# A change to a kernel

A Trainium2 kernel in raw Bass. Each change is traced through the code before it is run; then its result is given, and at the end why.

## The inputs

From the reference program:

~~~python
D_MODEL = 1024
BATCH = 1
SEQ = 128
DEPTH = 1
DEC_BATCH = 1
DEC_SEQ = 512
PAST_LEN = 128
GRID_W = 64
N_DIFF_HEADS = 4
DIFF_HEAD_DIM = 64
ATT_WIDTH = N_DIFF_HEADS * 2 * DIFF_HEAD_DIM
N_FOURIER_GROUPS = 4
FOURIER_GROUP_DIM = 128
FOURIER_WIDTH = N_FOURIER_GROUPS * FOURIER_GROUP_DIM
MIX_WIDTH = ATT_WIDTH + FOURIER_WIDTH
IN_WIDTH = 3 * ATT_WIDTH + FOURIER_WIDTH
ROPE_BASE = 10000.0
Q_BLOCK = 128
N_PEER_HEADS = 8
PEER_KEY_DIM = 256
N_KEYS = 128
N_EXPERTS = N_KEYS * N_KEYS
PEER_TOPK = 16
TOKEN_BLOCK = 128
EPS = 1e-6
kernel_name = "hybrid_diffattn_fnet_peer_dit_step"
_drawn_inputs = setup_inputs
def setup_inputs(seed: int = 0) -> dict:
    key = jax.random.key(seed)
    ks = jax.random.split(key, 24)
    f32 = jnp.float32
    nrm = lambda k, shp, sc: jax.random.normal(k, shp, f32) * sc
    D = D_MODEL
    cshape = (DEC_BATCH, DEPTH, PAST_LEN, N_DIFF_HEADS, 2 * DIFF_HEAD_DIM)
    return {
        "x_prompt": nrm(ks[0], (BATCH, SEQ, D), 1.0),
        "x_sample": nrm(ks[1], (DEC_BATCH, DEC_SEQ, D), 1.0),
        "cache_k": nrm(ks[2], cshape, 1.0),
        "cache_v": nrm(ks[3], cshape, 1.0),
        "c": nrm(ks[4], (DEC_BATCH, D), 1.0),
        "c_ctx": nrm(ks[5], (D,), 1.0),
        "w_mod": nrm(ks[6], (DEPTH, D, 6 * D), D ** -0.5),
        "b_mod": nrm(ks[7], (DEPTH, 6 * D), 0.01),
        "norm1_g": 1.0 + nrm(ks[8], (DEPTH, D), 0.05),
        "w_in": nrm(ks[9], (DEPTH, D, IN_WIDTH), D ** -0.5),
        "lam_q1": nrm(ks[10], (DEPTH, DIFF_HEAD_DIM), 0.1),
        "lam_k1": nrm(ks[11], (DEPTH, DIFF_HEAD_DIM), 0.1),
        "lam_q2": nrm(ks[12], (DEPTH, DIFF_HEAD_DIM), 0.1),
        "lam_k2": nrm(ks[13], (DEPTH, DIFF_HEAD_DIM), 0.1),
        "subln_g": 1.0 + nrm(ks[14], (DEPTH, 2 * DIFF_HEAD_DIM), 0.05),
        "w_fourier": nrm(ks[15], (DEPTH, N_FOURIER_GROUPS, FOURIER_GROUP_DIM, FOURIER_GROUP_DIM), FOURIER_GROUP_DIM ** -0.5),
        "w_out": nrm(ks[16], (DEPTH, MIX_WIDTH, D), MIX_WIDTH ** -0.5),
        "norm2_g": 1.0 + nrm(ks[17], (DEPTH, D), 0.05),
        "w_query": nrm(ks[18], (DEPTH, D, N_PEER_HEADS * PEER_KEY_DIM), D ** -0.5),
        "sub_keys": nrm(ks[19], (DEPTH, N_PEER_HEADS, 2, N_KEYS, PEER_KEY_DIM // 2), (PEER_KEY_DIM // 2) ** -0.5),
        "expert_u": nrm(ks[20], (DEPTH, N_EXPERTS, D), D ** -0.5),
        "expert_v": nrm(ks[21], (DEPTH, N_EXPERTS, D), 0.5),
        "final_g": 1.0 + nrm(ks[22], (D,), 0.05),
    }
def setup_inputs(seed=0):
    import zlib
    import numpy as np
    out = dict(_drawn_inputs(seed))
    spreads = {}
    factors = {'lam_q1': 5.712}
    for name, (base, spread) in spreads.items():
        noise = np.random.default_rng([zlib.crc32(name.encode()), seed]).standard_normal(out[name].shape)
        drawn = base * np.exp(spread * noise) if base else spread * noise
        out[name] = __import__('jax').numpy.asarray(drawn.astype(out[name].dtype))
    for name, factor in factors.items():
        out[name] = (out[name] * factor).astype(out[name].dtype)
    return out
~~~

## The kernel

This version passes the check below. Parts that the changes do not touch are left out, as marked.

~~~python
import math
from contextlib import ExitStack
import numpy as np
import concourse.bass as bass
from concourse import mybir
ds = bass.ds
P = 128
D = 1024
KD = D // P
NBLK = 5
NSMP = 4
H = 4
DH = 64
NC = 512
# ... lines 15 to 18 left out
PH = 8
TOPK = 16
NKEY = 128
SLOTS = PH * TOPK
LAM_INIT = 0.8 - 0.6 * math.exp(-0.3 * 0)
EPS = 1e-6
NEG = -3.0e38
WRING = 3
NB1 = NKEY
GRP = 4
NGRP = NB1 // GRP
TS = NSMP * P
ROWS = 8
RR = 4
# ... lines 33 to 38 stand in the diff
    jobs += [(("hT", b, half), "act") for b in range(NBLK) for half in range(2)]
    for c in ("k", "q"):
        for b in range(NBLK):
            jobs.append((("z", c, b), "act" if b == 0 else "dve"))
            if b >= 1:
                jobs.append((("headT", c, b - 1), "act"))
        jobs.append((("headT", c, NBLK - 1), "act"))
    jobs += [(("z", c, b), "act") for c in ("v", "f") for b in range(NBLK)]
    jobs += [(("fold", 0), "act"), (("fold", 1), "dve")]
    units = [(s, g) for s in range(2) for g in range(4)]
    for i, u in enumerate(units):
        jobs += [(("fcos",) + u, "act"), (("fsin",) + u, "dve")]
        if i:
            jobs.append((("fmix",) + units[i - 1], "act"))
    jobs.append((("fmix",) + units[-1], "act"))
    return jobs
def _phase2_jobs():
# ... lines 56 to 60 left out
    def query(b, g):
        return [(("query", b, g), "act"), (("score", b, g), "dve")]
# ... lines 63 to 70 left out
class Banks:
    def __init__(self, jobs, nbanks):
        self.pos = {name: n for n, (name, _) in enumerate(jobs)}
# ... lines 74 to 76 left out
    def emptied(self, n):
        return self.who[n], sum(w == self.who[n] for w in self.who[:n + 1])
    def count(self, who):
        return sum(w == who for w in self.who)
def program(nc, xall, condT, w_mod, b_mod, norm1_g, w_in, lam4, subln_g, w_fourier, w_out, norm2_g,
# ... lines 82 to 85 left out
    B1, B2 = Banks(_phase1_jobs(), 8), Banks(_phase2_jobs(), 4)
    ctx = ExitStack()
    with ctx:
        def sb(name, shape, dt=f32):
            return ctx.enter_context(nc.sbuf_tensor(name, shape, dt))
        def sem(name):
            return ctx.enter_context(nc.semaphore(name))
        ident = sb("ident", [P, P])
        ones = sb("ones", [1, 33])
        lam = sb("lam", [P, 8])
        gsub = sb("gsub", [P, 1])
        powe = sb("powe", [P, 8])
        ss = sb("ss", [P, NBLK])
        rstd = sb("rstd", [P, NBLK])
        amax = sb("amax", [P, 2, 2])
        asum = sb("asum", [P, 2, 2])
        ss4 = sb("ss4", [P, 2, H])
        iota = sb("iota", [P, NKEY])
        idx = sb("idx", [P, SLOTS], u32)
        idxn = sb("idxn", [P, 2, 2], u32)
        gates = sb("gates", [P, 2, SLOTS])
        dots = sb("dots", [P, SLOTS])
# ... lines 108 to 113 stand in the diff
        with nc.sbuf_tensor("arena_w", [P, ARENA - WO], f32) as arena_w:
            pass
        def cutout(lo, n, rows=slice(0, P)):
            return arena[rows, lo:lo + n] if lo < WO else arena_w[rows, lo - WO:lo - WO + n]
        X = cutout(XO, 5120).rearrange("p (b d) -> p b d", b=NBLK)
        F = cutout(XO, 2560).rearrange("p (b n) -> p b n", b=NBLK)
        fstage = cutout(XO + 2560, 2048).rearrange("p (r m n) -> p r m n", r=2, m=2)
        dftC = cutout(XO + 4608, 384).rearrange("p (m n) -> p m n", m=3)
        Wt = cutout(XO, 1280).rearrange("p (r n) -> p r n", r=2)
        probs = cutout(XO + 2560, 1280).rearrange("p (m n) -> p m n", m=2)
# ... lines 124 to 128 left out
        mixT = cutout(WO + WRING * KD * NC, 5120).rearrange("p (k t) -> p k t", k=KD)
        G2 = cutout(G2O, 2048).rearrange("p (c d) -> p c d", c=2)
        M = cutout(MO, 6144).rearrange("p (c w d) -> p c w d", c=2, w=3)
        SC2, SH2, G1 = range(3)
        h2T = cutout(MO, 5120).rearrange("p (k t) -> p k t", k=KD)
        fing = cutout(MO + 5120, 1024)
        wq7 = cutout(BO + 1024, 2048)
        wq = cutout(CO, 7 * 2048).rearrange("p (k n) -> p k n", k=7)
        keys = cutout(BO + 3072, 2048).rearrange("p (g n) -> p g n", g=16)
# ... lines 138 to 148 stand in the diff
        qTq = cutout(XO + 3072, 512).rearrange("p (g t) -> p g t", g=4)
        selT = cutout(XO + 3584, 768).rearrange("p (r w t) -> p r w t", r=2, w=3)
        best = cutout(XO + 4352, 256).rearrange("p (h w j) -> p h w j", h=PH, w=2)
        besti = cutout(XO + 4608, 256).bitcast(u32).rearrange("p (h w j) -> p h w j", h=PH, w=2)
        pos = cutout(XO + 4864, 128).bitcast(u32).rearrange("p (h j) -> p h j", h=PH)
        posb = cutout(XO + 4992, 128).bitcast(u32).rearrange("p (h j) -> p h j", h=PH)
        acc = cutout(XO, 4096).rearrange("p (b d) -> p b d", b=NSMP)
        acc0 = cutout(XO + 4096, 1024)
        XF = cutout(MO, 5120).rearrange("p (b d) -> p b d", b=NBLK)
        rowr = cutout(BO + 1024, RR * D).rearrange("p (r d) -> p r d", r=RR)
        V_hi, V_lo = sb("V_hi", [P, GRP, D], f32r), sb("V_lo", [P, GRP, D], f32r)
        C_hi, C_lo = sb("C_hi", [P, GRP, TS], f32r), sb("C_lo", [P, GRP, TS], f32r)
        V_in, gate_in = sb("V_in", [P, 2, D]), sb("gate_in", [P, GRP, TS])
        act_t = sb("act_t", [P, 2, TS])
        hT_hi, hT_lo = sb("hT_hi", [P, KD, TS], f32r), sb("hT_lo", [P, KD, TS], f32r)
        U_hi, U_lo = sb("U_hi", [P, 2, KD, P], f32r), sb("U_lo", [P, 2, KD, P], f32r)
        U_in = sb("U_in", [P, 2, KD, P])
        creg = cutout(CO, 15360)
        bmod = cutout(CO, 6144, slice(0, 1))
# ... lines 168 to 186 left out
        ps = ctx.enter_context(nc.psum_tensor("ps", [P, 8, NC], f32))
# ... lines 188 to 203 left out
        s_fill2 = sem("s_fill2"); s_act2 = sem("s_act2"); s_dve2 = sem("s_dve2")
        s_x1 = sem("s_x1"); s_sq2 = sem("s_sq2"); s_var2 = sem("s_var2"); s_rstd2 = sem("s_rstd2"); s_h2 = sem("s_h2")
        s_top = sem("s_top"); s_gexp = sem("s_gexp"); s_idx = sem("s_idx"); s_gate = sem("s_gate")
        s_staged = sem("s_staged"); s_ix = sem("s_ix")
        s_spill = sem("s_spill"); s_xf = sem("s_xf"); s_wq7 = sem("s_wq7")
        s_sel = sem("s_sel"); s_selT = sem("s_selT"); s_diff = sem("s_diff"); s_dsq = sem("s_dsq"); s_lhs1 = sem("s_lhs1"); s_rhs1 = sem("s_rhs1")
        s_gq = sem("s_gq"); s_gev = sem("s_gev"); s_gout = sem("s_gout")
# ... lines 211 to 220 left out
        s_step = sem("s_step"); s_accfree = sem("s_accfree"); s_setp = sem("s_setp")
# ... lines 222 to 236 left out
        def _(sp):
# ... lines 238 to 264 left out
            sp.wait_ge(s_fill2, B2.pos[("h2T", NBLK - 1, 1)] + 1)
            sp.dma_start(wq7, w_query_v[:, 7, :]).then_inc(s_wq7, 16)
            sp.dma_start(keys, keysT).then_inc(s_keys, 16)
            for b in range(1, NBLK):
                sp.wait_ge(s_gev, QUADS * b)
                sp.dma_start(gates_d[:, :, (b - 1) * P:b * P].rearrange("i p t -> p i t"), gbuf).then_inc(s_gout, 16)
# ... lines 271 to 279 left out
            sp.wait_ge(s_fill2, B2.total)
# ... lines 281 to 301 left out
            sp.dma_start(fing, final_g.unsqueeze(0).broadcast_to([P, D])).then_inc(s_fing, 16)
# ... lines 303 to 309 left out
        def _(pool):
# ... lines 311 to 314 left out
            def spread_mod(j):
                pool.wait_ge(s_rows, j + 1)
                part, half = j // 2, j % 2
                cols = slice(half * NC, (half + 1) * NC)
                for c in range(2):
                    if part < 2:
                        dst = M1[:, c, 1 - part, cols]
                    else:
                        dst = G2[:, c, cols] if part == 5 else M[:, c, {2: G1, 3: SH2, 4: SC2}[part], cols]
# ... lines 324 to 327 left out
            pool.wait_ge(s_var1, 1)
            pool.tensor_tensor(rstd[:, :], ss[:, :], powe[:, 0:NBLK], ALU.pow).then_inc(s_rstd1, 1)
            pool.wait_ge(s_rstd1, 1)
            for j in range(4, MOD_CH):
                spread_mod(j)
            pool.wait_ge(s_bc, 2 * MOD_CH)
            for b in range(NBLK):
                pool.wait_ge(s_avar, b + 1)
                pool.tensor_tensor(ss4[:, 1, :], ss4[:, 0, :], powe[:, 0:H], ALU.pow).then_inc(s_arstd, 1)
# ... lines 337 to 359 stand in the diff
                    pool.wait_ge(s_used, 2 * st - 2)
                at = (i - base) * ROWS + 2 * t
                src = idx[:, ds(at, 2)] if not isinstance(i, int) else idx[:, at:at + 2]
                pool.tensor_copy(idxn[:, t % 2, :], src).then_inc(s_ix, 1)
                pool.wait_ge(s_ix, st + 1)
                pool.sem_inc(s_staged, 1)
                for r in range(2):
                    row = 2 * (t % 2) + r
                    pool.indirect_dma_start(
# ... lines 369 to 372 left out
            pool.wait_ge(s_fill2, B2.total)
            for t in range(ROWS // 2):
                fetch(expert_u, 0, t, t < 2, 0)
            with pool.Fori(1, NGRP // 2) as i:
# ... lines 377 to 385 left out
        def _(act):
# ... lines 387 to 389 left out
            act.dma_start(lamv[:, :, :], lam4.unsqueeze(0).broadcast_to([P, 4, DH])).then_inc(s_const, 16)
            act.dma_start(gsub[:, :], subln_g.unsqueeze(1)).then_inc(s_const, 16)
            act.dma_start(gbc[:, 0, :], norm1_g.unsqueeze(0).broadcast_to([P, D])).then_inc(s_gbc, 16)
            act.dma_start(gbc[:, 1, :], norm2_g.unsqueeze(0).broadcast_to([P, D])).then_inc(s_gbc, 16)
# ... lines 394 to 399 left out
            act.activation(sil[:, :, 0:2], cond[:, :, :], ACT.Exp, scale=-1.0).then_inc(s_exps, 1)
            act.wait_ge(s_lamsum, 1)
            act.activation(lam[:, 2:4], lam[:, 0:2], ACT.Exp).then_inc(s_lamexp, 1)
            act.wait_ge(s_x, 16)
            for b in range(NBLK):
                if b:
                    act.wait_ge(s_sq1, b)
                act.activation(junk, X[:, b], ACT.Square, accum_out=ss[:, b:b + 1]).then_inc(s_sq1, 1)
# ... lines 408 to 411 left out
            for j in range(MOD_CH):
# ... lines 413 to 415 left out
                act.copy(rows[0:33, j % 2, :], src[0:33, :]).then_inc(s_rows, 1)
                act.wait_ge(s_rows, j + 1)
                act.nop().then_inc(s_act1, 1)
            def heads_out(name, dst):
                act.copy(dst, bank1(*name).rearrange("p (h t) -> p h t", h=H)).then_inc(s_act1, 1)
# ... lines 421 to 426 left out
            for b in range(NBLK):
                for half in range(2):
                    src = bank1("hT", b, half).rearrange("p (k t) -> p k t", k=4)
                    act.copy(HT[:, 4 * half:4 * half + 4, b * P:(b + 1) * P], src).then_inc(s_act1, 1)
            for ci, c in enumerate(("k", "q")):
                for b in range(NBLK):
                    if b == 0:
                        if ci:
                            act.wait_ge(s_fill1, B1.pos[("headT", "k", NBLK - 1)] + 1)
                            act.wait_ge(s_out, 16)
                        act.copy(heads[:, 0, :], bank1("z", c, 0)).then_inc(s_act1, 1)
                        if ci == 0:
                            act.wait_ge(s_act1, B1.emptied(B1.pos[("z", "k", 0)])[1])
                            act.dma_start(state_k, heads[:, 0, :]).then_inc(s_out, 16)
                    else:
                        dst = kT if c == "k" else qT
                        at = (b - 1) * P if c == "q" or b == 1 else b * P
                        heads_out(("headT", c, b - 1), dst[:, :, at:at + P])
                dst, at = (kT, 5 * P) if c == "k" else (qT, 4 * P)
                heads_out(("headT", c, NBLK - 1), dst[:, :, at:at + P])
            for b in range(NBLK):
                vb = 0 if b == 0 else b + 1
                act.copy(V[:, vb, :], bank1("z", "v", b)).then_inc(s_act1, 1)
                if b == 0:
                    act.wait_ge(s_act1, B1.emptied(B1.pos[("z", "v", 0)])[1])
                    act.dma_start(state_v, V[:, 0, :]).then_inc(s_out, 16)
            for b in range(NBLK):
                act.copy(F[:, b, :], bank1("z", "f", b)).then_inc(s_act1, 1)
            act.copy(fold[:, 0], bank1("fold", 0).rearrange("p (g n) -> p g n", g=4)).then_inc(s_act1, 1)
            units = [(s, g) for s in range(2) for g in range(4)]
            def mix_out(u):
                s, g = u
                src = bank1("fmix", s, g)
                if s == 0:
                    act.copy(mixT[:, 4 + g, 0:P], src[:, 0:P]).then_inc(s_act1, 1)
                else:
                    act.copy(mixT[:, 4 + g, P:NBLK * P], src).then_inc(s_act1, 1)
            for i, u in enumerate(units):
                w = NC if u[0] else P
                src = bank1("fcos", *u)
                act.copy(fstage[:, i % 2, 0, 0:w], src[:, 0:w]).then_inc(s_act1, 1)
# ... lines 468 to 484 left out
            def weights_out(i):
# ... lines 486 to 489 left out
                if b == 0:
                    act.copy(WtT[:, i % 2, 0, :], ps[:, 4, 0:P]).then_inc(s_wTc, 1)
                else:
                    act.copy(WtT[:, i % 2, 0:4, :], ps[:, 4, :].rearrange("p (s n) -> p s n", s=4))
                    act.copy(WtT[:, i % 2, 4, :], ps[:, 5, 0:P]).then_inc(s_wTc, 1)
            def att_squares(b):
# ... lines 496 to 498 left out
                for h in range(H):
                    ins = act.activation(att[:, h * P:(h + 1) * P], ps[:, 6, h * P:(h + 1) * P], ACT.Square,
                                         accum_out=ss4[:, 0, h:h + 1])
                ins.then_inc(s_asq, 1)
            def att_out(b):
                act.wait_ge(s_attT, b + 1)
                act.activation(mixT[:, 0:4, b * P:(b + 1) * P], ps[:, 7, :].rearrange("p (h t) -> p h t", h=H),
                               ACT.Copy, scale=lam[:, 7:8]).then_inc(s_mix, 1)
# ... lines 507 to 516 left out
            att_out(NBLK - 1)
            for b in range(NBLK):
                act.wait_ge(s_x1, 2 * (b + 1))
                act.activation(H2[:, b], X[:, b], ACT.Square, accum_out=ss[:, b:b + 1]).then_inc(s_sq2, 1)
            def bank2(*name):
                i = B2.pos[name]
                act.wait_ge(s_fill2, i + 1)
                return ps[:, i % 4, :]
            act.wait_ge(s_h2, NBLK)
            for b in range(NBLK):
# ... lines 527 to 572 stand in the diff
                else:
                    act.wait_ge(s_fill2, B2.total)
                    act.copy(hT_hi[:, :, :], h2T[:, :, P:]).then_inc(s_hThi, 1)
# ... lines 576 to 582 stand in the diff
                    act.wait_ge(s_a, n - 1)
                act.copy(U_hi[:, r], U_in[:, r]).then_inc(s_uhi, 1)
            def experts(i, first, last):
                for j in range(GRP):
                    n = i * GRP + j
                    if not (last and j == GRP - 1):
                        split_u(n + 1, (j + 1) % 2, 16 * (i * 2 + (j + 1) // 2 + 1), first and j == 0)
                    act.wait_ge(s_vin[j % 2], 16 * (i * 2 + j // 2 + 1))
                    if not first:
                        act.wait_ge(s_vb, 8 * i)
                    act.copy(V_hi[:, j], V_in[:, j % 2]).then_inc(s_vhi, 1)
                    act.wait_ge(s_a, n + 1)
                    if not (first and j < 2):
                        act.wait_ge(s_clo, n - 1)
                    act.activation(act_t[:, j % 2], ps[:, j % 2, :], ACT.Gelu).then_inc(s_ge, 1)
                    act.wait_ge(s_c, n + 1)
                    act.copy(C_hi[:, j], act_t[:, j % 2]).then_inc(s_chi, 1)
# ... lines 600 to 608 left out
            for b in range(NBLK):
                act.wait_ge(s_x2, b + 1)
                act.activation(acc0 if b == 0 else acc[:, b - 1], XF[:, b], ACT.Square, accum_out=ss[:, b:b + 1]).then_inc(s_sq3, 1)
        @block.vector
        def _(dve):
            steps = [0]
            def link(ins):
                steps[0] += 1
                ins.then_inc(s_step, 1)
                dve.wait_ge(s_step, steps[0])
# ... lines 619 to 622 left out
            dve.tensor_reduce(lam[:, 0:2], lamv[:, 0:2, :], AX.X, ALU.add).then_inc(s_lamsum, 1)
# ... lines 624 to 633 left out
            dve.tensor_scalar(lam[:, 7:8], gsub[:, :], 1.0 - LAM_INIT, None, ALU.mult).then_inc(s_lam, 1)
            dve.wait_ge(s_sq1, NBLK)
            dve.tensor_scalar(ss[:, :], ss[:, :], 1.0 / D, EPS, ALU.mult, ALU.add).then_inc(s_var1, 1)
# ... lines 637 to 642 left out
            for b in range(NBLK):
# ... lines 644 to 646 left out
                dve.tensor_tensor(H1[:, b], H1[:, b], M1[:, c, 1, :], ALU.add).then_inc(s_h1, 1)
# ... lines 648 to 656 left out
            def rope(c, b, count):
                z = bank1("z", c, b)
                if b >= 2:
                    dve.wait_ge(s_fill1, B1.pos[("headT", c, b - 2)] + 1)
                elif c == "q":
                    dve.wait_ge(s_fill1, B1.pos[("headT", "k", 3)] + 1)
# ... lines 663 to 673 left out
                for w in range(2):
                    sw = sin[:, :, w, :].unsqueeze(1).broadcast_to([P, 8, 2, 16])
                    ins = dve.tensor_tensor(t1[:, :, :, w, :], zu[:, :, :, 1 - w, :], sw, ALU.mult)
                steps[0] += 1
                ins.then_inc(s_step, 1)
                dve.wait_ge(s_step, steps[0])
                dve.tensor_tensor(out, ropet[:, 0, :], ropet[:, 1, :], ALU.add).then_inc(s_dve1, 1)
# ... lines 681 to 690 left out
            for i, u in enumerate(units):
                w = NC if u[0] else P
                src = bank1("fsin", *u)
                if i >= 2:
                    dve.wait_ge(s_fill1, B1.pos[("fmix",) + units[i - 2]] + 1)
                dve.tensor_copy(fstage[:, i % 2, 1, 0:w], src[:, 0:w]).then_inc(s_dve1, 1)
            dve.wait_ge(s_lam, 1)
            def neg_max(i):
# ... lines 699 to 705 left out
                dve.tensor_scalar(amax[:, i % 2, :], amax[:, i % 2, :], DH ** -0.5, None, ALU.mult).then_inc(s_amax, 1)
            def combine(i):
# ... lines 708 to 715 left out
                dve.scalar_tensor_tensor(out=Wt[:, i % 2, 0:n_], in0=probs[:, 1, 0:n_], scalar=asum[:, i % 2, 1:2],
                                         in1=Wt[:, i % 2, 0:n_], op0=ALU.mult, op1=ALU.add).then_inc(s_w, 1)
            def att_norm(b):
                dve.wait_ge(s_asq, b + 1)
                dve.tensor_scalar(ss4[:, 0, :], ss4[:, 0, :], 1.0 / P, EPS, ALU.mult, ALU.add).then_inc(s_avar, 1)
                dve.wait_ge(s_arstd, b + 1)
                dve.tensor_tensor(att.rearrange("p (h e) -> p h e", h=H), ps[:, 6, :].rearrange("p (h e) -> p h e", h=H),
                                  ss4[:, 1, :].unsqueeze(2).broadcast_to([P, H, P]), ALU.mult).then_inc(s_att, 1)
# ... lines 724 to 731 left out
            def bank2(*name):
                i = B2.pos[name]
                dve.wait_ge(s_fill2, i + 1)
                return ps[:, i % 4, :]
            for b in range(NBLK):
                c = min(b, 1)
                dve.wait_ge(s_xr[b], 16)
                for half in range(2):
                    cols = slice(half * NC, (half + 1) * NC)
                    src = bank2("merge", b, half)
                    dve.tensor_tensor(H2[:, b, cols], src, M[:, c, G1, cols], ALU.mult).then_inc(s_dve2, 1)
                    dve.wait_ge(s_dve2, B2.emptied(B2.pos[("merge", b, half)])[1])
                    dve.tensor_tensor(X[:, b, cols], X[:, b, cols], H2[:, b, cols], ALU.add).then_inc(s_x1, 1)
            for b in range(NBLK):
                c = min(b, 1)
                dve.wait_ge(s_sq2, b + 1)
                dve.tensor_scalar(ss[:, b:b + 1], ss[:, b:b + 1], 1.0 / D, EPS, ALU.mult, ALU.add).then_inc(s_var2, 1)
                dve.wait_ge(s_rstd2, b + 1)
# ... lines 750 to 777 stand in the diff
                dve.tensor_tensor(top[:, :, :], top[:, :, :],
                                  gsum[:, 1, :].unsqueeze(2).broadcast_to([P, PH, TOPK]),
                                  ALU.subtract).then_inc(s_top, 1)
                link(dve.tensor_copy(idxf.rearrange("p h w j -> p (h w j)"), besti[:, :, :, :].rearrange("p h w j -> p (h w j)")))
                link(dve.tensor_scalar(posb[:, :, :], pos[:, :, :], 4, None, ALU.logical_shift_right))
                link(dve.tensor_scalar(pos[:, :, :], pos[:, :, :], 15, None, ALU.bitwise_and))
                if n:
                    dve.wait_ge(s_fill2, B2.pos[("selT", n)] + 1)
                for w, source in ((0, posb), (1, pos)):
                    link(dve.tensor_copy(posf[:, :], source[:, :, :].rearrange("p h j -> p (h j)")))
                    link(dve.tensor_tensor(onehot, posf[:, :].unsqueeze(2).broadcast_to([P, SLOTS, TOPK]),
                                           iota[:, 0:TOPK].unsqueeze(1).broadcast_to([P, SLOTS, TOPK]), ALU.is_equal))
                    o4 = onehot.rearrange("p (h s) j -> p h s j", h=PH)
                    link(dve.tensor_tensor(o4, o4, idxf[:, :, w, :].unsqueeze(2).broadcast_to([P, PH, TOPK, TOPK]), ALU.mult))
                    link(dve.tensor_reduce(sel[:, w, :], onehot, AX.X, ALU.add))
                if b == 0:
                    dve.scalar_tensor_tensor(out=idx[:, :], in0=sel[:, 0, :], scalar=float(NKEY), in1=sel[:, 1, :],
                                             op0=ALU.mult, op1=ALU.add).then_inc(s_idx, 1)
            def gate_weights(n):
                b = ORDER[n]
                dve.wait_ge(s_gexp, n + 1)
                link(dve.tensor_reduce(gsum[:, 0, :], top[:, :, :], AX.X, ALU.add))
# ... lines 800 to 835 stand in the diff
            def split_u(n, r, first):
                dve.wait_ge(s_uhi, n + 1)
                dve.tensor_tensor(U_lo[:, r], U_in[:, r], U_hi[:, r].bitcast(f32), ALU.subtract).then_inc(s_ulo, 1)
            def experts(i, first, last, prompt_row):
                for j in range(GRP):
                    n = i * GRP + j
                    if not (last and j == GRP - 1):
                        split_u(n + 1, (j + 1) % 2, False)
                    dve.wait_ge(s_vhi, n + 1)
                    dve.tensor_tensor(V_lo[:, j], V_in[:, j % 2], V_hi[:, j].bitcast(f32), ALU.subtract).then_inc(s_vlo, 1)
                    dve.wait_ge(s_gin[j], 16 * (i + 1))
                    dve.wait_ge(s_ge, n + 1)
                    dve.tensor_tensor(act_t[:, j % 2], act_t[:, j % 2], gate_in[:, j], ALU.mult).then_inc(s_c, 1)
                    dve.wait_ge(s_chi, n + 1)
                    dve.tensor_tensor(C_lo[:, j], act_t[:, j % 2], C_hi[:, j].bitcast(f32), ALU.subtract).then_inc(s_clo, 1)
                for q in range(8):
                    prompt_row(i, q)
                    dve.wait_ge(s_vb, 8 * i + q + 1)
                    part = acc[:, q // 2, (q % 2) * NC:(q % 2 + 1) * NC]
                    dve.tensor_tensor(part, part, ps[:, 4 + q % 4, :], ALU.add).then_inc(s_flush, 1)
            def dot_row(i, q):
                r = q % RR
                dve.wait_ge(s_row[r], 16 * (2 * i + q // RR + 1))
                at = i * ROWS + q
                dst = dots[:, at:at + 1] if isinstance(at, int) else dots[:, ds(at, 1)]
                dve.scalar_tensor_tensor(out=rowr[:, r, :], in0=rowr[:, r, :], scalar=1.0, in1=H2[:, 0],
                                         op0=ALU.mult, op1=ALU.mult, accum_out=dst).then_inc(s_used, 1)
            def add_row(i, q):
# ... lines 864 to 866 left out
                at = (i - NGRP // 2) * ROWS + q
                c = coef[:, at:at + 1] if isinstance(at, int) else coef[:, ds(at, 1)]
                dve.scalar_tensor_tensor(out=acc0, in0=rowr[:, r, :], scalar=c, in1=acc0,
                                         op0=ALU.mult, op1=ALU.add).then_inc(s_used, 1)
            split_u(0, 0, True)
            dve.wait_ge(s_gate, NBLK)
            dve.wait_ge(s_gq, QUADS * NSMP)
            dve.memset(cutout(XO, 5120), 0.0).then_inc(s_acc0, 1)
# ... lines 875 to 879 left out
            dve.tensor_tensor(coef[:, :], dots[:, :], gates[:, 0, :], ALU.mult).then_inc(s_coef, 1)
# ... lines 881 to 887 left out
            for b in range(NBLK):
                a = acc0 if b == 0 else acc[:, b - 1]
                link(dve.tensor_tensor(a, a, G2[:, min(b, 1), :], ALU.mult))
                dve.tensor_tensor(XF[:, b], XF[:, b], a, ALU.add).then_inc(s_x2, 1)
            dve.wait_ge(s_fing, 16)
            for b in range(NBLK):
                dve.wait_ge(s_sq3, b + 1)
                dve.tensor_scalar(ss[:, b:b + 1], ss[:, b:b + 1], 1.0 / D, EPS, ALU.mult, ALU.add).then_inc(s_var3, 1)
                dve.wait_ge(s_rstd3, b + 1)
                dve.scalar_tensor_tensor(out=XF[:, b], in0=XF[:, b], scalar=rstd[:, b:b + 1], in1=fing,
                                         op0=ALU.mult, op1=ALU.mult).then_inc(s_y, 1)
        @block.tensor
        def _(pe):
# ... lines 901 to 933 left out
            def z(c, b):
# ... lines 935 to 938 left out
                pe.wait_ge(s_act1, B1.emptied(B1.pos[("hT", b, 1)])[1])
# ... lines 940 to 943 left out
                if b == NBLK - 1:
                    pe.wait_ge(s_fill1, B1.pos[("z", c, b)] + 1)
# ... lines 946 to 978 left out
            def fourier_ch(u):
# ... lines 980 to 983 left out
                pe.wait_ge(s_act1, B1.emptied(B1.pos[("fcos", s, g)])[1])
                pe.wait_ge(s_dve1, B1.emptied(B1.pos[("fsin", s, g)])[1])
                nc.tensor.matmul(out[:, 0:w], fold[:, 0, g, :], fstage[:, i % 2, 0, 0:w], start=True, stop=False)
                nc.tensor.matmul(out[:, 0:w], fold[:, 1, g, :], fstage[:, i % 2, 1, 0:w], start=False, stop=True).then_inc(s_fill1, 1)
            pe.wait_ge(s_act1, B1.emptied(B1.pos[("z", "f", NBLK - 1)])[1])
# ... lines 989 to 998 left out
            def scores(i):
                b, h = UNITS[i]
                for m in range(2):
# ... lines 1002 to 1004 left out
                    part = slice(DH * m, DH * m + DH)
# ... lines 1006 to 1047 left out
            def bank2(*name):
                i = B2.pos[name]
                if i >= 4:
                    who, n = B2.emptied(i - 4)
                    pe.wait_ge(s_act2 if who == "act" else s_dve2, n)
                return ps[:, i % 4, :]
# ... lines 1054 to 1057 left out
            for b in range(NBLK):
                for half in range(2):
                    out = bank2("merge", b, half)
                    for k in range(KD):
                        last = nc.tensor.matmul(out, mixT[:, k, b * P:(b + 1) * P], chunk[:, (OUT_C + half) % WRING, k, :],
                                                start=(k == 0), stop=(k == KD - 1))
                    last.then_inc(s_fill2, 1)
            for b in range(NBLK):
                pe.wait_ge(s_h2, b + 1)
                for half in range(2):
                    out = bank2("h2T", b, half)
                    for k in range(4):
# ... lines 1070 to 1090 stand in the diff
                for w, src in enumerate((sel[:, 0, :], sel[:, 1, :], gates[:, 1, :])):
# ... lines 1092 to 1134 stand in the diff
                return nc.tensor.matmul(out, lo, rhi, start=False, stop=stop)
            def experts(i, first):
                for j in range(GRP):
                    n = i * GRP + j
                    pe.wait_ge(s_ulo, n + 1)
                    if not (first and j < 2):
                        pe.wait_ge(s_ge, n - 1)
                    for k in range(KD):
                        last = products3(ps[:, j % 2, :], U_hi[:, j % 2, k, :], U_lo[:, j % 2, k, :],
                                         hT_hi[:, k, :], hT_lo[:, k, :], k == 0, k == KD - 1)
                    last.then_inc(s_a, 1)
                for q in range(8):
                    if not (first and q < 4):
                        pe.wait_ge(s_flush, 8 * i + q - 3)
                    for j in range(GRP):
# ... lines 1150 to 1152 left out
                        tok = slice((q // 2) * P, (q // 2 + 1) * P)
# ... lines 1154 to 1158 left out
            pe.wait_ge(s_act2, B2.count("act"))
            pe.wait_ge(s_dve2, B2.count("dve"))
            pe.wait_ge(s_gev, QUADS * NSMP)
# ... lines 1162 to 1212 left out
~~~

## The check

Each version is built for the chip and then run in the instruction-level simulator with its race detector on. The run must end, and the outputs must be finite and agree with the reference within bounds. A version can fail by a data race, a semaphore race, a deadlock, NaN or inf, wrong values, a read of memory that it has not written, or a refusal by the build. The simulator fills memory that was never written with NaN and refuses most reads of bytes that still belong to an earlier tile.

## Change 1, to the kernel above

~~~diff
--- before.py
+++ after.py
@@ -33,6 +33,9 @@
 ORDER = (1, 2, 3, 4, 0)
 QUAD = 4
 QUADS = P // QUAD
+PARTS = 8
+PART = QUADS // PARTS
+LR, RR1 = 4, 3
 def _phase1_jobs():
     jobs = [(("mod", j), "act") for j in range(MOD_CH)]
     jobs.append((("keyT", "cache"), "act"))
@@ -108,6 +111,7 @@
         coef = sb("coef", [P, SLOTS])
         sel = sb("sel", [P, 2, SLOTS])
         gsum = sb("gsum", [P, 2, PH])
+        rhs_more = sb("rhs_more", [P, QUAD, NKEY])
         XO, G2O, MO, BO, WO, CO = 0, 5120, 7168, 13312, 18432, 35840
         ARENA = 51200
         arena = sb("arena", [P, WO])
@@ -138,11 +142,11 @@
         gbuf = cutout(WO, NKEY * P).rearrange("p (i t) -> p i t", i=NKEY)
         lhs1 = [cutout(lo + w * 512, 512).rearrange("p (t n) -> p t n", t=QUAD)
                 for lo in (WO + 16384, MO + 5120) for w in range(2)]
-        rhs1 = cutout(CO + 14336, 1024).rearrange("p (r t n) -> p r t n", r=2, t=4)
+        rhs1 = [cutout(CO + 14336 + w * 512, 512).rearrange("p (t n) -> p t n", t=QUAD) for w in range(2)] + [rhs_more[:, :, :]]
         onehot = cutout(XO, 2048).rearrange("p (s j) -> p s j", j=TOPK)
-        cand = cutout(XO + 2048, 256)
-        rest = cutout(XO + 2304, 256).rearrange("p (w n) -> p w n", w=2)
-        cand2 = cutout(XO + 2304, 256)
+        cand = [cutout(lo, 256) for lo in (XO + 2048, XO)]
+        rest = [cutout(lo, 256).rearrange("p (w n) -> p w n", w=2) for lo in (XO + 2304, XO + 256)]
+        cand2 = [cutout(lo, 256) for lo in (XO + 2304, XO + 256)]
         idxf = cutout(XO + 2560, 256).rearrange("p (h w j) -> p h w j", h=PH, w=2)
         top = cutout(XO + 2816, 128).rearrange("p (h j) -> p h j", h=PH)
         posf = cutout(XO + 2944, 128)
@@ -337,23 +341,15 @@
             for b in range(NBLK):
                 pool.wait_ge(s_var2, b + 1)
                 pool.tensor_tensor(rstd[:, b:b + 1], ss[:, b:b + 1], powe[:, 0:1], ALU.pow).then_inc(s_rstd2, 1)
-            def key_diff(b, it, u, first):
-                q = (b - 1) * QUADS + it * 4 + u
-                if not first:
-                    pool.wait_ge(s_gq, q - 3)
-                at = (it * 4 + u) * QUAD
-                part = slice(at, at + QUAD) if isinstance(at, int) else ds(at, QUAD)
-                pool.tensor_tensor(lhs1[u], iota[:, :].unsqueeze(1).broadcast_to([P, QUAD, NKEY]),
-                                   selT[:, b % 2, 1, part].unsqueeze(2).broadcast_to([P, QUAD, NKEY]),
-                                   ALU.subtract).then_inc(s_diff, 1)
             for b in range(1, NBLK):
                 pool.wait_ge(s_selT, b)
-                if b == 1:
-                    for u in range(4):
-                        key_diff(b, 0, u, True)
-                with pool.Fori(1 if b == 1 else 0, QUADS // 4) as it:
-                    for u in range(4):
-                        key_diff(b, it, u, False)
+                for p in range(QUADS):
+                    q = (b - 1) * QUADS + p
+                    if q >= LR:
+                        pool.wait_ge(s_gq, q - LR + 1)
+                    pool.tensor_tensor(lhs1[q % LR], iota[:, :].unsqueeze(1).broadcast_to([P, QUAD, NKEY]),
+                                       selT[:, b % 2, 1, p * QUAD:(p + 1) * QUAD].unsqueeze(2).broadcast_to([P, QUAD, NKEY]),
+                                       ALU.subtract).then_inc(s_diff, 1)
             def fetch(table, i, t, first, base):
                 st = i * (ROWS // 2) + t
                 if not first:
@@ -527,46 +523,40 @@
                 for half in range(2):
                     src = bank2("h2T", b, half).rearrange("p (k t) -> p k t", k=4)
                     act.copy(h2T[:, 4 * half:4 * half + 4, b * P:(b + 1) * P], src).then_inc(s_act2, 1)
+            def one_hot(q):
+                act.wait_ge(s_diff, q + 1)
+                act.activation(lhs1[q % LR], lhs1[q % LR], ACT.Square).then_inc(s_dsq, 1)
+                act.wait_ge(s_dsq, q + 1)
+                act.activation(lhs1[q % LR], lhs1[q % LR], ACT.Relu, bias=1.0, scale=-1.0).then_inc(s_lhs1, 1)
             def dense_gates(b, part):
-                def square(q, u):
-                    act.wait_ge(s_diff, q + 1)
-                    act.activation(lhs1[u], lhs1[u], ACT.Square).then_inc(s_dsq, 1)
-                with act.Fori(2 * part, 2 * part + 2) as it:
-                    q0 = (b - 1) * QUADS + it * 4
-                    square(q0, 0)
-                    for u in range(4):
-                        if u < 3:
-                            square(q0 + u + 1, u + 1)
-                        act.wait_ge(s_dsq, q0 + u + 1)
-                        act.activation(lhs1[u], lhs1[u], ACT.Relu, bias=1.0, scale=-1.0).then_inc(s_lhs1, 1)
-                        if u >= 1:
-                            gates_out(q0, it, u - 1)
-                    gates_out(q0, it, 3)
-            def gates_out(q0, it, u):
-                act.wait_ge(s_gq, q0 + u + 1)
-                act.copy(gbuf[:, :, ds((it * 4 + u) * QUAD, QUAD)],
-                         ps[:, 4 + u, :].rearrange("p (t n) -> p n t", t=QUAD)).then_inc(s_gev, 1)
+                for p in range(part * PART, (part + 1) * PART):
+                    q = (b - 1) * QUADS + p
+                    act.wait_ge(s_gq, q + 1)
+                    act.copy(gbuf[:, :, p * QUAD:(p + 1) * QUAD],
+                             ps[:, 4 + q % 4, :].rearrange("p (t n) -> p n t", t=QUAD)).then_inc(s_gev, 1)
+                    if p + LR - 1 < QUADS:
+                        one_hot(q + LR - 1)
             def query_out(b, g):
                 act.copy(qTq, bank2("query", b, g).rearrange("p (g t) -> p g t", g=4)).then_inc(s_act2, 1)
             def sel_out(b):
                 act.copy(selT[:, b % 2], bank2("selT", b)[:, 0:3 * P].rearrange("p (w t) -> p w t", w=3)).then_inc(s_act2, 1)
                 act.wait_ge(s_act2, B2.emptied(B2.pos[("selT", b)])[1])
                 act.nop().then_inc(s_selT, 1)
+                for p in range(LR - 1):
+                    one_hot((b - 1) * QUADS + p)
             act.wait_ge(s_spill, 16)
             query_out(ORDER[0], 0)
             query_out(ORDER[0], 1)
             for n, b in enumerate(ORDER):
                 if n:
                     sel_out(n)
-                query_out(b, 2)
                 if n >= 2:
                     act.wait_ge(s_gout, 16 * (n - 1))
-                if n:
-                    dense_gates(n, 0)
-                query_out(b, 3)
-                if n:
-                    dense_gates(n, 1)
-                    dense_gates(n, 2)
+                for part in range(PARTS - 2):
+                    if part in (1, 3):
+                        query_out(b, 2 + part // 2)
+                    if n:
+                        dense_gates(n, part)
                 if n + 1 < NBLK:
                     query_out(ORDER[n + 1], 0)
                     query_out(ORDER[n + 1], 1)
@@ -576,7 +566,8 @@
                 act.wait_ge(s_top, n + 1)
                 act.activation(top[:, :, :], top[:, :, :], ACT.Exp).then_inc(s_gexp, 1)
                 if n:
-                    dense_gates(n, 3)
+                    dense_gates(n, PARTS - 2)
+                    dense_gates(n, PARTS - 1)
             def split_u(n, r, k, first):
                 act.wait_ge(s_uin[r], k)
                 if not first:
@@ -750,28 +741,52 @@
                 link(dve.scalar_tensor_tensor(out=H2[:, b], in0=X[:, b], scalar=rstd[:, b:b + 1],
                                               in1=M[:, c, SC2, :], op0=ALU.mult, op1=ALU.mult))
                 dve.tensor_tensor(H2[:, b], H2[:, b], M[:, c, SH2, :], ALU.add).then_inc(s_h2, 1)
-            def retrieve(b, g):
+            def note(ins):
+                steps[0] += 1
+                ins.then_inc(s_step, 1)
+                return steps[0]
+            def key_tops(b, g):
                 bank = bank2("score", b, g).rearrange("p (h w n) -> p h w n", h=2, w=2)
+                chains = [(hh, w) for hh in range(2) for w in range(2)]
+                done = [note(dve.max(best[:, 2 * g + hh, w, 0:8], bank[:, hh, w, :])) for hh, w in chains]
+                for c, (hh, w) in enumerate(chains):
+                    h = 2 * g + hh
+                    dve.wait_ge(s_step, done[c])
+                    dve.max_index(besti[:, h, w, 0:8], best[:, h, w, 0:8], bank[:, hh, w, :])
+                    ins = dve.match_replace(rest[hh][:, w, :], best[:, h, w, 0:8], bank[:, hh, w, :], NEG)
+                    done[c] = note(ins)
+                for c, (hh, w) in enumerate(chains):
+                    dve.wait_ge(s_step, done[c])
+                    done[c] = note(dve.max(best[:, 2 * g + hh, w, 8:16], rest[hh][:, w, :]))
+                for c, (hh, w) in enumerate(chains):
+                    h = 2 * g + hh
+                    dve.wait_ge(s_step, done[c])
+                    ins = dve.max_index(besti[:, h, w, 8:16], best[:, h, w, 8:16], rest[hh][:, w, :])
+                    if c == 3:
+                        ins.then_inc(s_dve2, 1)
+            def pair_tops(g):
+                done = []
                 for hh in range(2):
                     h = 2 * g + hh
-                    for w in range(2):
-                        s = bank[:, hh, w, :]
-                        link(dve.max(best[:, h, w, 0:8], s))
-                        dve.max_index(besti[:, h, w, 0:8], best[:, h, w, 0:8], s)
-                        link(dve.match_replace(rest[:, w, :], best[:, h, w, 0:8], s, NEG))
-                    for w in range(2):
-                        link(dve.max(best[:, h, w, 8:16], rest[:, w, :]))
-                        ins = dve.max_index(besti[:, h, w, 8:16], best[:, h, w, 8:16], rest[:, w, :])
-                    if hh == 1:
-                        ins.then_inc(s_dve2, 1)
-                    c3 = cand.rearrange("p (i j) -> p i j", i=TOPK)
-                    link(dve.tensor_tensor(c3, best[:, h, 0, :].unsqueeze(2).broadcast_to([P, TOPK, TOPK]),
-                                           best[:, h, 1, :].unsqueeze(1).broadcast_to([P, TOPK, TOPK]), ALU.add))
-                    link(dve.max(top[:, h, 0:8], cand))
-                    dve.max_index(pos[:, h, 0:8], top[:, h, 0:8], cand)
-                    link(dve.match_replace(cand2, top[:, h, 0:8], cand, NEG))
-                    link(dve.max(top[:, h, 8:16], cand2))
-                    link(dve.max_index(pos[:, h, 8:16], top[:, h, 8:16], cand2))
+                    c3 = cand[hh].rearrange("p (i j) -> p i j", i=TOPK)
+                    done.append(note(dve.tensor_tensor(
+                        c3, best[:, h, 0, :].unsqueeze(2).broadcast_to([P, TOPK, TOPK]),
+                        best[:, h, 1, :].unsqueeze(1).broadcast_to([P, TOPK, TOPK]), ALU.add)))
+                for hh in range(2):
+                    dve.wait_ge(s_step, done[hh])
+                    done[hh] = note(dve.max(top[:, 2 * g + hh, 0:8], cand[hh]))
+                for hh in range(2):
+                    h = 2 * g + hh
+                    dve.wait_ge(s_step, done[hh])
+                    dve.max_index(pos[:, h, 0:8], top[:, h, 0:8], cand[hh])
+                    done[hh] = note(dve.match_replace(cand2[hh], top[:, h, 0:8], cand[hh], NEG))
+                for hh in range(2):
+                    dve.wait_ge(s_step, done[hh])
+                    done[hh] = note(dve.max(top[:, 2 * g + hh, 8:16], cand2[hh]))
+                for hh in range(2):
+                    h = 2 * g + hh
+                    dve.wait_ge(s_step, done[hh])
+                    done[hh] = note(dve.max_index(pos[:, h, 8:16], top[:, h, 8:16], cand2[hh]))
             def select(n):
                 b = ORDER[n]
                 link(dve.tensor_copy(gsum[:, 1, :], top[:, :, 0]))
@@ -800,36 +815,34 @@
                 link(dve.reciprocal(gsum[:, 0, :], gsum[:, 0, :]))
                 dve.tensor_tensor(gates[:, min(b, 1), :].rearrange("p (h j) -> p h j", h=PH), top[:, :, :],
                                   gsum[:, 0, :].unsqueeze(2).broadcast_to([P, PH, TOPK]), ALU.mult).then_inc(s_gate, 1)
-            def key_gates(b, it, u, first):
-                q = (b - 1) * QUADS + it * 4 + u
-                if not first:
-                    dve.wait_ge(s_gq, q - 1)
-                at = (it * 4 + u) * QUAD
-                for t in range(QUAD):
-                    one = slice(at + t, at + t + 1) if isinstance(at, int) else ds(at + t, 1)
-                    ins = dve.tensor_scalar(rhs1[:, u % 2, t, :], iota[:, :], selT[:, b % 2, 0, one],
-                                            selT[:, b % 2, 2, one], ALU.is_equal, ALU.mult)
-                ins.then_inc(s_rhs1, 1)
             def gate_rows(b, part):
                 if part == 0:
                     dve.wait_ge(s_selT, b)
-                if b == 1 and part == 0:
-                    for u in range(4):
-                        key_gates(b, 0, u, u < 2)
-                with dve.Fori(1 if b == 1 and part == 0 else 2 * part, 2 * part + 2) as it:
-                    for u in range(4):
-                        key_gates(b, it, u, False)
+                for p in range(part * PART, (part + 1) * PART):
+                    q = (b - 1) * QUADS + p
+                    if q >= RR1:
+                        dve.wait_ge(s_gq, q - RR1 + 1)
+                    for t in range(QUAD):
+                        at = p * QUAD + t
+                        ins = dve.tensor_scalar(rhs1[q % RR1][:, t, :], iota[:, :], selT[:, b % 2, 0, at:at + 1],
+                                                selT[:, b % 2, 2, at:at + 1], ALU.is_equal, ALU.mult)
+                    ins.then_inc(s_rhs1, 1)
             dve.wait_ge(s_out, 32)
             dve.wait_ge(s_spill, 16)
             for n, b in enumerate(ORDER):
-                retrieve(b, 0)
-                for g in range(1, 4):
-                    retrieve(b, g)
-                    if n:
-                        gate_rows(n, g - 1)
+                for g in range(4):
+                    key_tops(b, g)
+                    if n and g:
+                        gate_rows(n, 2 * g - 2)
+                    dve.wait_ge(s_step, steps[0])
+                    pair_tops(g)
+                    if n and g:
+                        gate_rows(n, 2 * g - 1)
+                dve.wait_ge(s_step, steps[0])
                 select(n)
                 if n:
-                    gate_rows(n, 3)
+                    gate_rows(n, PARTS - 2)
+                    gate_rows(n, PARTS - 1)
                 gate_weights(n)
             dve.wait_ge(s_hThi, 1)
             dve.tensor_tensor(hT_lo[:, :, :], h2T[:, :, P:], hT_hi[:, :, :].bitcast(f32), ALU.subtract).then_inc(s_hTlo, 1)
@@ -1070,21 +1083,23 @@
                         last = nc.tensor.transpose(out[:, k * P:(k + 1) * P],
                                                    H2[:, b, (4 * half + k) * P:(4 * half + k + 1) * P], ident[:, :])
                     last.then_inc(s_fill2, 1)
-            def query(b, g):
-                out = bank2("query", b, g)
-                for j in range(4):
+            def query(b, g, half):
+                i = B2.pos[("query", b, g)]
+                out = bank2("query", b, g) if half == 0 else ps[:, i % 4, :]
+                for j in (2 * half, 2 * half + 1):
                     for k in range(KD):
                         c = (4 * g + j) * P
                         last = nc.tensor.matmul(out[:, j * P:(j + 1) * P], wq[:, k, c:c + P] if k < 7 else wq7[:, c:c + P],
                                                 h2T[:, k, b * P:(b + 1) * P],
                                                 start=(k == 0), stop=(k == KD - 1))
-                last.then_inc(s_fill2, 1)
-                out = bank2("score", b, g)
-                pe.wait_ge(s_act2, B2.emptied(B2.pos[("query", b, g)])[1])
-                for j in range(4):
-                    last = nc.tensor.matmul(out[:, j * P:(j + 1) * P], qTq[:, j, :], keys[:, 4 * g + j, :],
-                                            start=True, stop=True)
-                last.then_inc(s_fill2, 1)
+                if half:
+                    last.then_inc(s_fill2, 1)
+                    out = bank2("score", b, g)
+                    pe.wait_ge(s_act2, B2.emptied(i)[1])
+                    for j in range(4):
+                        last = nc.tensor.matmul(out[:, j * P:(j + 1) * P], qTq[:, j, :], keys[:, 4 * g + j, :],
+                                                start=True, stop=True)
+                    last.then_inc(s_fill2, 1)
             def selT_fill(b):
                 pe.wait_ge(s_gate, b)
                 out = bank2("selT", b)
@@ -1092,43 +1107,34 @@
                     last = nc.tensor.transpose(out[:, w * P:(w + 1) * P], src, ident[:, :])
                 last.then_inc(s_fill2, 1)
             def dense_gates(b, part):
-                def four(it, u, first):
-                    q = (b - 1) * QUADS + it * 4 + u
+                for p in range(part * PART, (part + 1) * PART):
+                    q = (b - 1) * QUADS + p
                     pe.wait_ge(s_lhs1, q + 1)
                     pe.wait_ge(s_rhs1, q + 1)
-                    if not first:
+                    if q >= 4:
                         pe.wait_ge(s_gev, q - 3)
                     for t in range(QUAD):
-                        last = nc.tensor.matmul(ps[:, 4 + u, t * P:(t + 1) * P], lhs1[u][:, t, :], rhs1[:, u % 2, t, :],
-                                                start=True, stop=True)
+                        last = nc.tensor.matmul(ps[:, 4 + q % 4, t * P:(t + 1) * P], lhs1[q % LR][:, t, :],
+                                                rhs1[q % RR1][:, t, :], start=True, stop=True)
                     last.then_inc(s_gq, 1)
-                if b == 1 and part == 0:
-                    for u in range(4):
-                        four(0, u, True)
-                with pe.Fori(1 if b == 1 and part == 0 else 2 * part, 2 * part + 2) as it:
-                    for u in range(4):
-                        four(it, u, False)
             pe.wait_ge(s_wq, 16)
             pe.wait_ge(s_wq7, 16)
             pe.wait_ge(s_keys, 16)
             pe.wait_ge(s_act2, B2.emptied(B2.pos[("h2T", NBLK - 1, 1)])[1])
-            query(ORDER[0], 0)
-            query(ORDER[0], 1)
+            for g in range(2):
+                query(ORDER[0], g, 0)
+                query(ORDER[0], g, 1)
             for n, b in enumerate(ORDER):
                 if n:
                     selT_fill(n)
-                query(b, 2)
-                if n:
-                    dense_gates(n, 0)
-                query(b, 3)
-                if n:
-                    dense_gates(n, 1)
-                    dense_gates(n, 2)
+                ahead = [(b, 2, 0), (b, 2, 1), (b, 3, 0), (b, 3, 1)]
                 if n + 1 < NBLK:
-                    query(ORDER[n + 1], 0)
-                    query(ORDER[n + 1], 1)
-                if n:
-                    dense_gates(n, 3)
+                    ahead += [(ORDER[n + 1], 0, 0), (ORDER[n + 1], 0, 1), (ORDER[n + 1], 1, 0), (ORDER[n + 1], 1, 1)]
+                for part in range(PARTS):
+                    if part < len(ahead):
+                        query(*ahead[part])
+                    if n:
+                        dense_gates(n, part)
             def products3(out, hi, lo, rhi, rlo, start, stop):
                 nc.tensor.matmul(out, hi, rhi, start=start, stop=False)
                 nc.tensor.matmul(out, hi, rlo, start=False, stop=False)
~~~

### Trace

1. The hunks in order.
 - Constants: `PARTS = 8`, `PART = 4`, `LR = 4`, `RR1 = 3`.
 - SBUF: new `rhs_more`; `rhs1` becomes three separate slots; `cand`, `rest` and `cand2` get a second copy at XO..XO+768.
 - Pool: the `lhs1` differences are unrolled (`s_gq`, `s_diff`).
 - ACT: `one_hot`, `dense_gates` in eight parts, three one-hots in `sel_out`, and query copies at parts 1 and 3 and after part 5.
 - ACT tail: parts 6 and 7 follow the Exp.
 - DVE: `key_tops` and `pair_tops` replace `retrieve`; `gate_rows` is unrolled with `rhs1[q % RR1]`.
 - PE: `query` is split in halves, `dense_gates` unrolled, and the two interleaved through `ahead`.

2. Does `rhs_more` fit? Small tensors up to `gsum` sum to 4992 B: 512+132+32+4+32+20+20+16+16+32+512+512+16+1024+512+512+1024+64. With `rhs_more` at 2048 B this is 7040 B, or 7168 B if each is rounded to 32 B. The two arena pieces take 51200*4 = 204800 B. The peak is then 211968 B against about 212,800 B (about 208 KiB). The tensors printed after `arena_w` is released sum to 126976 B, less than its 131072 B; lines 168 to 186 are left out. The printed peak fits by about 850 B.

3. Do the new scratch copies collide? `cand[1]` is XO..XO+256 and `rest[1]` is XO+256..XO+768, both inside `onehot` (XO..XO+2048). The only printed user of `onehot` is `select` on DVE, where each write and read is linked. The old X bytes there are protected by `dve.wait_ge(s_spill, 16)` before the loop. `idxf` starts at XO+2560 and `rest[0]` ends at XO+2816, but `rest` already overlapped `idxf` in the old layout, and both are touched only by DVE, with waits between. This closes.

4. Are the DVE chains ordered? In `key_tops`, each `max` is noted and waited before `max_index` and `match_replace`; each `match_replace` is noted before the second `max`, and that `max` is waited before its `max_index`. `dve.wait_ge(s_step, steps[0])` precedes `pair_tops`, so `best` is complete. The last `max_index` instructions write `besti` without a note; later noted DVE instructions, with waits on them, stand between those and `besti`'s reader in `select`. `cand2[hh]` overwrites half of `rest[hh]` after its readers and two further waited steps. All increments of `s_step` come from DVE, so no different incrementer can meet a wait.

5. Are `lhs1` and `rhs1` slots reused safely? Pool writes slot q%4 after `s_gq >= q-3`: q=4 waits 1, q=5 waits 2, q=127 waits 124, each meaning the matmuls of q-4 are done. DVE writes q%3 after `s_gq >= q-2`: q=3 waits 1, for the reader of slot 0. ACT squares and applies Relu only after `s_diff` and `s_dsq`. PE waits for `s_lhs1`, `s_rhs1` and, for bank 4+q%4, `s_gev >= q-3`. These orders hold.

6. Does ACT produce one-hots early enough? `sel_out` makes p=0,1,2, and after evacuating p ACT makes p+3. For p=3, PE needs one-hot 3, made after evacuation of p=0. For p=31, one-hot 31 is made after evacuation of p=28, and the guard `p + LR - 1 < QUADS` ends there. No cycle arises between these two loops on their own.

7. Is split `query` legal on its bank? Half 0 waits for the bank through `bank2`; half 1 reuses `ps[:, i % 4, :]` and writes columns 256..511. Each 128-column group is finished before the next `start`, and dense matmuls use banks 4..7. `qTq` is rewritten only after the next query fill, issued after the previous score matmuls on PE; the Trainium skill's page on TensorE says matmuls start and complete in program order. This closes.

8. Next, the interleaving of PE and ACT, block n=0. PE issues query halves with no dense part. ACT copies `query_out(b,2)`, `(b,3)`, then `(ORDER[1],0)` and `(ORDER[1],1)`. The orders agree, and ACT only then waits for `s_top`. n=0 passes this point.

9. Block n=1, b=2, next block 3. PE's `ahead` is, by part: 0 (2,2,0); 1 (2,2,1); 2 (2,3,0); 3 (2,3,1); 4 (3,0,0); 5 (3,0,1); 6 (3,1,0); 7 (3,1,1). In each part the query comes before `dense_gates(n, part)`. ACT runs `query_out(b, 2)` then dense part 1, and `query_out(b, 3)` then dense part 3. PE's half-1 query at part 1 waits for the first copy and at part 3 for the second; both are ahead of the matching ACT dense part, so they are met.

10. Does part 5 agree as well? PE at part 5 calls `query(3, 0, 1)`, which ends with `pe.wait_ge(s_act2, B2.emptied(i)[1])` before the score. That count includes the ACT copy of query (3,0). Only after it does PE enter `dense_gates(1, 5)`, p=20..23, q=20..23. ACT's loop `for part in range(PARTS - 2)` covers parts 0..5, and `if part in (1, 3)` adds no copy at 5. Thus ACT executes `dense_gates(1, 5)` first, whose first line is `act.wait_ge(s_gq, 21)`. `query_out(ORDER[n + 1], 0)` stands after the loop.

11. Can either wait be met elsewhere? `s_gq` is incremented in the printed code only by PE's dense loop; after part 4 it is 20, and the 21st increment is behind PE's wait. `s_act2` at that point holds ten h2T copies, queries (1,0),(1,1),(1,2),(1,3),(2,0),(2,1), selT 1, and queries (2,2),(2,3): 10+6+1+2 = 19. Query (3,0) is the twentieth act job. The job list lines are left out, but `s_fill2` is waited at pos+1, so positions must follow PE's fill order, giving 20. ACT cannot supply it while blocked.

12. Could running ahead help? ACT and PE each process their waits in program order, and both blocked waits stand in front of the instruction the other needs. DVE and Pool increment neither semaphore. The old order ran dense parts 1 and 2 on PE before the next block's queries, matching ACT; the new order does not.

13. Weighing: space is tight but closes, and the slot, scratch and bank orderings before this point close. The cycle at n=1, part 5 holds on every schedule. The forecast is a hang with PE on `s_act2 >= 20` and ACT on `s_gq >= 21`.

Verdict before the run: it deadlocks (chance of passing: 3 in 100).

### Result

The version deadlocked.

~~~text
DeadlockException: Deadlock detected!
simulate(): machine quiescent with 50 timeline(s) still parked — deadlock:
  core 0 I-106: parked on SemWait { wait: SyncWait { sync_type: semaphore, id: 177, ant_name: Some("s_gev"), wait_mode: sem_ge_imm, wait_value: Some(32), wait_reg: None }, receive_overhead_ns: 0 }
  core 0 I-1467: parked on SemWait { wait: SyncWait { sync_type: semaphore, id: 176, ant_name: Some("s_gq"), wait_mode: sem_ge_imm, wait_value: Some(21), wait_reg: None }, receive_overhead_ns: 8 }
  core 0 I-3478: parked on SemWait { wait: SyncWait { sync_type: semaphore, id: 176, ant_name: Some("s_gq"), wait_mode: sem_ge_imm, wait_value: Some(21), wait_reg: None }, receive_overhead_ns: 7 }
[cut]
~~~

## Trying a fix

Steps 9 to 12 found this fault: ACT's dense part 5 and PE's wait for query (3,0) form the cycle. The two printed `s_gq` waits at 21 fit that stall; which engines own them is not printed. The `s_gev` wait at 32 is SP's first `gates_d` store. The message is cut before any `s_act2` line.

~~~diff
--- before.py
+++ after.py
@@ -556,10 +556,9 @@
                     if part in (1, 3):
                         query_out(b, 2 + part // 2)
+                    if part == 5 and n + 1 < NBLK:
+                        query_out(ORDER[n + 1], 0)
                     if n:
                         dense_gates(n, part)
-                if n + 1 < NBLK:
-                    query_out(ORDER[n + 1], 0)
-                    query_out(ORDER[n + 1], 1)
-                else:
+                if n + 1 == NBLK:
                     act.wait_ge(s_fill2, B2.total)
                     act.copy(hT_hi[:, :, :], h2T[:, :, P:]).then_inc(s_hThi, 1)
@@ -568,4 +567,7 @@
                 if n:
                     dense_gates(n, PARTS - 2)
+                if n + 1 < NBLK:
+                    query_out(ORDER[n + 1], 1)
+                if n:
                     dense_gates(n, PARTS - 1)
             def split_u(n, r, k, first):
~~~

ACT now copies the next block's queries 0 and 1 just before dense parts 5 and 7, as PE fills them. Moving only the first would leave a cycle: PE's p=27 needs the one-hot made after p=24. `s_top` needs scores and gate rows up to part 5, all available before ACT's part 6. The order of `s_act2` increments and the SBUF total stay the same. The left-out job list and a race hidden behind the hang remain the risk. Chance of passing: 88 in 100.

The patched version passed the check.

The run confirms that the cycle is gone and that no second fault hid behind it in the simulator; the patched version was not run on a chip. The patch cures the fault and adds no semaphore wait. It gives up ACT's copy of the next block's query 1 ahead of the Exp and dense part 6. At n=1 to 3 PE's split order could not feed that copy anyway; at n=0, which has no dense parts, it could. The two moved copies were not tested apart.

## Why change 1 failed

The deciding rule comes from the code: each engine meets its waits in program order, so a hand-over copy must stand before its engine's first wait on what the other engine does after that copy. Before the change PE and ACT walked queries and dense parts in one shared sequence. The Trainium skill's page on debugging hangs names unsatisfiable semaphore waits as a cause, so a chip would hang too.

The trace in hindsight. The forecast was right. Step 10 decided it, with step 12 excluding other incrementers in the printed code. False steps:
 - Step 1: "XO..XO+768"; the second copies end at XO+512.
 - Step 3: "`rest[1]` is XO+256..XO+768"; it is 256 elements, ending at XO+512. "`rest[0]` ends at XO+2816" is also wrong: it ends at XO+2560, where `idxf` starts, so "`rest` already overlapped `idxf`" is false.
 - Step 4: "overwrites half of `rest[hh]`"; both are 256 elements at one address, so all of it.

None touches the finding, and the patched version passed with these scratch addresses unchanged. Step 11's count of 20 rests on left-out job lines, as it says. Step 2's total rests partly on left-out lines; the runs show the build fitted.

To carry over. When work on one engine is re-interleaved with waits on another, write both engines' sequences side by side per part and check that each handed-over copy stands before the first wait that needs the other engine's later work.
